# A change to a kernel

A Trainium2 kernel in Tile for eight cores. Each change is traced through the code before it is run; then its result is given, and at the end why.

## The inputs

From the reference program:

~~~python
D_MODEL = 1024
BATCH = 1
SEQ = 1024
DEPTH = 1
MIX_WIDTH = D_MODEL
POOL_CH = D_MODEL // 4
POOL_GROUPS = 4
POOL_GROUP_DIM = POOL_CH // POOL_GROUPS
POOL_WINDOWS = (2, 4, 8, 16)
CONV_CH = D_MODEL // 4
DW_CONV_LEN = 31
MEM_TOKENS = 256
MEM_HEADS = 4
MEM_CH = D_MODEL // 2
MEM_HEAD_DIM = MEM_CH // MEM_HEADS
IN_PROJ_WIDTH = POOL_CH + 2 * CONV_CH + MEM_CH
N_EXPERTS = 64
TOP_K = 8
EXPERT_DIM = D_MODEL // 4
SHARED_DIM = D_MODEL // 4
ROUTED_SCALE = 2.5
MOE_BLOCK = 128
LN_EPS = 1e-5
DEEPNORM_ALPHA = float((2 * DEPTH) ** 0.25)
DEEPNORM_BETA = float((8 * DEPTH) ** -0.25)
kernel_name = "hymba_pool_conformer_memattn_moe_deepnorm"
_drawn_inputs = setup_float32
def setup_float32(seed: int = 0) -> dict:
    key = jax.random.key(0)
    ks = jax.random.split(key, 26)
    f32 = jnp.float32
    nrm = lambda k, shape, scale: jax.random.normal(k, shape, f32) * scale
    L = DEPTH
    return {
        "x": nrm(ks[0], (BATCH, SEQ, D_MODEL), 1.0),
        "mem": nrm(ks[1], (BATCH, MEM_TOKENS, D_MODEL), 1.0),
        "w_in": nrm(ks[2], (L, D_MODEL, IN_PROJ_WIDTH), D_MODEL ** -0.5),
        "w_pool": nrm(ks[3], (L, POOL_GROUPS, POOL_GROUP_DIM, POOL_GROUP_DIM), POOL_GROUP_DIM ** -0.5),
        "pool_scale": 1.0 + nrm(ks[4], (L, POOL_CH), 0.02),
        "w_dw": nrm(ks[5], (L, DW_CONV_LEN, CONV_CH), DW_CONV_LEN ** -0.5),
        "b_dw": nrm(ks[6], (L, CONV_CH), 0.02),
        "conv_norm_g": 1.0 + nrm(ks[7], (L, CONV_CH), 0.02),
        "conv_norm_b": nrm(ks[8], (L, CONV_CH), 0.02),
        "w_kv": nrm(ks[9], (L, D_MODEL, 2 * MEM_CH), D_MODEL ** -0.5),
        "w_out": nrm(ks[10], (L, MIX_WIDTH, D_MODEL), MIX_WIDTH ** -0.5 * DEEPNORM_BETA),
        "ln1_g": 1.0 + nrm(ks[11], (L, D_MODEL), 0.02),
        "ln1_b": nrm(ks[12], (L, D_MODEL), 0.02),
        "w_router": nrm(ks[13], (L, D_MODEL, N_EXPERTS), D_MODEL ** -0.5),
        "router_bias": nrm(ks[14], (L, N_EXPERTS), 0.01),
        "w_gate": nrm(ks[15], (L, N_EXPERTS, D_MODEL, EXPERT_DIM), D_MODEL ** -0.5),
        "w_up": nrm(ks[16], (L, N_EXPERTS, D_MODEL, EXPERT_DIM), D_MODEL ** -0.5),
        "w_down": nrm(ks[17], (L, N_EXPERTS, EXPERT_DIM, D_MODEL), EXPERT_DIM ** -0.5 * DEEPNORM_BETA),
        "w_gate_sh": nrm(ks[18], (L, D_MODEL, SHARED_DIM), D_MODEL ** -0.5),
        "w_up_sh": nrm(ks[19], (L, D_MODEL, SHARED_DIM), D_MODEL ** -0.5),
        "w_down_sh": nrm(ks[20], (L, SHARED_DIM, D_MODEL), SHARED_DIM ** -0.5 * DEEPNORM_BETA),
        "ln2_g": 1.0 + nrm(ks[21], (L, D_MODEL), 0.02),
        "ln2_b": nrm(ks[22], (L, D_MODEL), 0.02),
        "mem_norm_g": 1.0 + nrm(ks[23], (D_MODEL,), 0.02),
        "mem_norm_b": nrm(ks[24], (D_MODEL,), 0.02),
    }
def setup_float32(seed=0):
    import zlib
    import numpy as np
    out = dict(_drawn_inputs(seed))
    spreads = {}
    factors = {'pool_scale': 10.256,
     'b_dw': 3.132,
     'conv_norm_g': 12.042,
     'conv_norm_b': 11.91,
     'ln2_g': 20.662,
     'ln2_b': 21.341,
     'mem_norm_g': 8.0,
     'mem_norm_b': 10.68}
    for name, (base, spread) in spreads.items():
        noise = np.random.default_rng([zlib.crc32(name.encode()), seed]).standard_normal(out[name].shape)
        drawn = base * np.exp(spread * noise) if base else spread * noise
        out[name] = __import__('jax').numpy.asarray(drawn.astype(out[name].dtype))
    for name, factor in factors.items():
        out[name] = (out[name] * factor).astype(out[name].dtype)
    return out
def setup_inputs():
    return {k: jnp.asarray(v).astype(jnp.bfloat16) for k, v in setup_float32(0).items()}
~~~

## The kernel

This version passes the check below. Parts that the changes do not touch are left out, as marked.

~~~python
import numpy as np
import ml_dtypes
import concourse.bass as bass
from concourse import mybir
F32 = mybir.dt.float32
F16 = mybir.dt.float16
BF = mybir.dt.bfloat16
U32 = mybir.dt.uint32
I32 = mybir.dt.int32
ALU = mybir.AluOpType
ACTF = mybir.ActivationFunctionType
AX = mybir.AxisListType
ALL8 = ("core_a", "core_b", "hbm")
# ... lines 14 to 35 stand in the diff
        t0 = 128 * c
        for g, w in enumerate((2, 4, 8, 16)):
            lo = w // 2
            hi = w - 1 - lo
            for t in range(128):
                a, b = max(t0 + t - lo, 0), min(t0 + t + hi + 1, 1024)
                for s in range(a, b):
                    v = 1.0 / (b - a) - (1.0 if s == t0 + t else 0.0)
                    r = s - t0
                    if 0 <= r < 128:
                        p16[c, r, g * 128 + t] = v
                    elif r < 0:
                        p16[c, r + 16, 512 + g * 128 + t] = v
                    else:
                        p16[c, r - 128 + 16, 512 + g * 128 + t] = v
        for j in range(8):
            p16[c, 8 * c + j, 1024 + j] = 1.0
        p32[c, 0:16, 0] = 0.0 if c == 0 else 1.0
# ... lines 54 to 60 stand in the diff
    return c16, p16, p32, cbf
def kernel(tc, ins, outs):
    nc = tc.nc
    x, mem = ins["x"], ins["mem"]
    out = outs[0]
    V, S, G, T, SP = nc.vector, nc.scalar, nc.gpsimd, nc.tensor, nc.sync
    c16n, p16n, p32n, cbfn = _consts()
    c16d = nc.inline_tensor(c16n)
# ... lines 69 to 71 left out
    pid = SP.partition_id()
    from contextlib import ExitStack
    with ExitStack() as es:
        dram = es.enter_context(tc.tile_pool(name="dram", bufs=1, space=bass.MemoryType.DRAM))
        cp = es.enter_context(tc.sbuf_pool(name="cp", bufs=1))
        wp = es.enter_context(tc.sbuf_pool(name="wp", bufs=1))
        pt = es.enter_context(tc.psum_pool(name="pt", bufs=2))
        pm = es.enter_context(tc.psum_pool(name="pm", bufs=3))
        pa = es.enter_context(tc.psum_pool(name="pa", bufs=3))
        def PT(shape, dt=F16):
            return pt.tile(shape, dt, name="t", tag="t")
        def PM(shape, dt=F32):
            return pm.tile(shape, dt, name="m", tag="m")
# ... lines 85 to 91 stand in the diff
        p32 = cp.tile([128, 16], F32, name="p32")
        x1 = cp.tile([128, 1024], F16, name="x1")
        zero = cp.tile([128, 1024], BF, name="zero")
        pw = cp.tile([128, 4], F32, name="pw")
        wg_e = wp.tile([128, 6, 8, 512], BF, name="wg_e")
        wd_e = wp.tile([128, 6, 2, 1024], BF, name="wd_e")
        wg_s = wp.tile([128, 8, 512], BF, name="wg_s")
        wd_s = wp.tile([128, 2, 1024], BF, name="wd_s")
        hTs = cp.tile([128, 2, 128], F16, name="hTs")
# ... lines 101 to 107 stand in the diff
        V.memset(pw[:], -0.5)
        def rstd_of(dst, var_ap, n):
            G.tensor_tensor(dst, var_ap, pw[:, 0:n], ALU.pow)
# ... lines 111 to 118 stand in the diff
            m1 = mstk.enter_context(tc.sbuf_pool(name="m1", bufs=1))
            mem_sb = m1.tile([128, 2, 1024], BF, name="mem_sb")
            wkv = m1.tile([128, 8, 128], BF, name="wkv")
            x_sb = ap.tile([128, 1024], BF, name="x_sb")
            xh = ap.tile([32, 1024], BF, name="xh")
            wout = ap.tile([128, 8, 1024], BF, name="wout")
            wdw = ap.tile([31, 256], BF, name="wdw")
            bdw = ap.tile([1, 256], BF, name="bdw")
            cng = ap.tile([128, 256], BF, name="cng")
            cnb = ap.tile([128, 256], BF, name="cnb")
            wpl = ap.tile([128, 2, 128], BF, name="wpl")
            ln1g = ap.tile([128, 1024], BF, name="ln1g")
            ln1b = ap.tile([128, 1024], BF, name="ln1b")
# ... lines 132 to 237 stand in the diff
                inc = cc.remote_dma_broadcast_einops(kvg[:], kvs[:], remote_sem=cc.sems[0], repeat="R p f -> S p R f")
                cc.wait_inc(cc.sems[0], inc, acquire=[kvg[:]])
            mstk.close()
            astk = ExitStack()
            a2 = astk.enter_context(tc.sbuf_pool(name="a2", bufs=1, reuse_waits="tile"))
            xT = ap.tile([128, 8, 160], BF, name="xT")
            xhT = ap.tile([128, 8, 32], BF, name="xhT")
            V.tensor_scalar(xh[:], xh[:], p32[0:32, 0:1], None, ALU.mult)
# ... lines 246 to 252 stand in the diff
            V.tensor_copy(xT[:, :, 0:16], ps[:, :, 0:16])
            V.tensor_copy(xT[:, :, 144:160], ps[:, :, 16:32])
            S.copy(xhT[:], ps[:])
            wps = PT([128, 2, 32], BF)
            for ct in range(2):
                T.transpose(wps[:, ct, 0:31], wdw[:, ct * 128:(ct + 1) * 128], ibf[0:31, 0:31])
            wdT = ap.tile([128, 2, 32], F32, name="wdT")
# ... lines 260 to 266 stand in the diff
                vg = PM([128, 160])
                for k in range(8):
                    T.matmul(vg[:], win[:, k, 512 + ct * 128:640 + ct * 128], xT[:, k, :], start=(k == 0), stop=(k == 7))
                for k in range(8):
                    T.matmul(va[:], win[:, k, 256 + ct * 128:384 + ct * 128], xT[:, k, :], start=(k == 0), stop=(k == 7))
                th = ap.tile([128, 160], F32, name="th", tag="th", bufs=2)
                S.activation(th[:], vg[:], ACTF.Tanh, scale=0.5)
                V.scalar_tensor_tensor(glu[:, ct, :], th[:], 1.0, va[:], ALU.add, ALU.mult)
            cv = PA([128, 256])
            for ct in range(2):
# ... lines 277 to 280 left out
            mxT = ap.tile([128, 8, 128], F16, name="mxT")
            def ln_stats(src_list, name):
                st6 = ap.tile([128, len(src_list), 6], F32, name="st6" + name)
                mv = ap.tile([128, 4], F32, name="mv" + name)
# ... lines 285 to 290 left out
            mv = ln_stats([cv[:]], "c")
# ... lines 292 to 298 left out
            ps = PT([128, 2, 128])
# ... lines 300 to 304 left out
            up = PM([128, 256])
# ... lines 306 to 312 left out
            dps = PM([128, 4, 128])
            for g in range(4):
                c0 = (g // 2) * 128
                T.matmul(dps[:, g, :], uo[:, c0:c0 + 128], p16[:, g * 128:(g + 1) * 128], start=True, stop=False)
                T.matmul(dps[:, g, :], uh[:, c0:c0 + 128], p16[0:32, 512 + g * 128:640 + g * 128], start=False, stop=True)
            dT = ap.tile([128, 2, 128], F16, name="dT")
            for g in range(4):
                r0 = 64 * (g % 2)
                S.copy(dT[r0:r0 + 64, g // 2, :], dps[r0:r0 + 64, g, :])
            yp = PM([128, 2, 128])
# ... lines 323 to 329 stand in the diff
                    T.matmul(qps[:, h, :], win[:, k, 768 + h * 128:896 + h * 128], xT[:, k, 16:144], start=(k == 0), stop=(k == 7))
            qh = ap.tile([128, 4, 128], F16, name="qh")
            ql = ap.tile([128, 4, 128], F16, name="ql")
            S.copy(qh[:], qps[:])
            V.tensor_tensor(ql[:], qps[:], qh[:], ALU.subtract)
            vsb = a2.tile([128, 4, 2, 128], F16, name="vsb")
            ps = PT([128, 8, 128])
            for h in range(4):
# ... lines 338 to 341 left out
            nm = ap.tile([128, 4], F32, name="nm")
# ... lines 343 to 347 left out
            for hp in range(2):
# ... lines 349 to 361 left out
                for hh in range(2):
                    h = 2 * hp + hh
                    V.tensor_scalar(pn[:, h, :], pe[:, h, :], rden[:, h:h + 1], None, ALU.mult)
                ps = PT([128, 4, 128])
                for hh in range(2):
                    for t in range(2):
                        T.transpose(ps[:, 2 * hh + t, :], pn[:, 2 * hp + hh, 128 * t:128 * t + 128], ident)
                V.tensor_copy(pTs[:, 2 * hp:2 * hp + 2], ps[:].rearrange("p (h t) d -> p h t d", h=2))
            ops = PM([128, 4, 128])
            for h in range(4):
# ... lines 372 to 377 stand in the diff
                for c in range(8):
                    T.matmul(mp[:], mxT[:, c, :], wout[:, c, n * 512:(n + 1) * 512], start=(c == 0), stop=(c == 7))
# ... lines 380 to 386 stand in the diff
                x1T = a2.tile([128, 8, 128], F16, name="x1T")
# ... lines 388 to 394 stand in the diff
                rt = a2.tile([128, 6, 64], F32, name="rt")
                rs_ = a2.tile([128, 12], F32, name="rs_")
                gt = a2.tile([128, 64], F16, name="gt")
                S.activation(rt[:, 0, :], lg[:], ACTF.Tanh, scale=0.5)
                V.tensor_scalar(rt[:, 1, :], rt[:, 0, :], 0.5, 0.5, ALU.mult, ALU.add)
                V.tensor_tensor(rt[:, 2, :], rt[:, 1, :], rb[:], ALU.add)
                V.max(rs_[:, 0:8], rt[:, 2, :])
                V.match_replace(rt[:, 3, :], rs_[:, 0:8], rt[:, 2, :], -1e30)
                V.tensor_tensor(rt[:, 4, :], rt[:, 2, :], rt[:, 3, :], ALU.not_equal)
# ... lines 404 to 409 stand in the diff
                V.tensor_copy(gTs[:], ps[:])
# ... lines 411 to 416 stand in the diff
            sg = a2.tile([128, 256], F32, name="sg")
            hs = a2.tile([128, 256], F16, name="hs")
            S.activation(sg[:], gu[:, 0:256], ACTF.Silu)
            V.tensor_tensor(hs[:], sg[:], gu[:, 256:512], ALU.mult)
            ps = PT([128, 2, 128])
            for t in range(2):
                T.transpose(ps[:, t, :], hs[:, t * 128:(t + 1) * 128], ident)
            V.tensor_copy(hTs[:], ps[:])
            astk.close()
# ... lines 426 to 535 stand in the diff
                V.tensor_copy(cnt[:, 2:3], stp[:])
                dj = bp.tile([64, NX], F32, name="dj")
                aj = bp.tile([64, NX], F32, name="aj")
                b1 = bp.tile([64, NX], F16, name="b1")
                V.tensor_scalar(dj[:], p32[0:64, 1:1 + NX], cnt[:, 2:3], None, ALU.subtract)
# ... lines 541 to 586 stand in the diff
                inc = cc.remote_dma_broadcast_einops(rec[:], part[0:1024, :], remote_sem=cc.sems[0], rearrange="R (S p) f -> S p R f")
                cc.wait_inc(cc.sems[0], inc, acquire=[rec[:]])
            r2 = fp.tile([128, 1024], F32, name="r2")
            for n in range(2):
                f = PA([128, 512])
                for t in range(2):
                    T.matmul(f[:], hTs[:, t, :], wd_s[:, t, n * 512:(n + 1) * 512], start=(t == 0), stop=False)
                for r in range(8):
                    T.matmul(f[:], ibf, rec[:, r, n * 512:(n + 1) * 512], start=False, stop=(r == 7))
                V.scalar_tensor_tensor(r2[:, n * 512:(n + 1) * 512], x1[:, n * 512:(n + 1) * 512], ALPHA, f[:], ALU.mult, ALU.add)
            st6 = fp.tile([128, 2, 6], F32, name="st6f")
            mv = fp.tile([128, 4], F32, name="mvf")
# ... lines 599 to 607 left out
            with tc.collective(replica_groups=GROUPS, shared_outs=[oall[:]], sems=1) as cc:
                inc = cc.remote_dma_broadcast_einops(oall[:], ob[:], remote_sem=cc.sems[0], repeat="R p f -> S p R f")
                cc.wait_inc(cc.sems[0], inc, acquire=[oall[:]])
            SP.dma_start(out=out[0].rearrange("(r p) f -> p r f", p=128), in_=oall[:])
~~~

## The check

Each version is built for the chip and then run in the instruction-level simulator with its race detector on. The run must end, and the outputs must be finite and agree with the reference within bounds. A version can fail by a data race, a semaphore race, a deadlock, NaN or inf, wrong values, a read of memory that it has not written, or a refusal by the build. The simulator fills memory that was never written with NaN and refuses most reads of bytes that still belong to an earlier tile. Tile gives a tile its slot at its first write; tiles of one tag take their slots in the order in which the code first writes them, while other ready work may be reordered; a deadlock over slots is found when the kernel is built.

## Change 1, to the kernel above

~~~diff
--- before.py
+++ after.py
@@ -14,22 +14,21 @@
 GROUPS = [list(range(8))]
 ALPHA = float(2 ** 0.25)
 EPS = 1e-5
-CAP = 192
-HC = 96
-NX = 6
+CAP = 128
+NX = 8
 NP = 8 + NX
 def input_shard_spec():
     return {"w_kv": (None, None, ALL8)}
 def _consts():
     c16 = np.zeros((128, 544), np.float16)
     c16[:, 0:128] = np.eye(128)
-    c16[:, 128:320] = np.arange(CAP)[None, :] + 1
+    c16[:, 128:256] = np.arange(CAP)[None, :] + 1
     c16[:, 320:448] = CAP
     c16[0:64, 448:512] = np.triu(np.ones((64, 64)), 1)
     c16[0:64, 512] = np.arange(64)
     c16[:, 513] = 1.0
     c16[:, 520:528] = np.arange(8)[None, :] * 128 + np.arange(128)[:, None] + 1
-    c16[:, 528:533] = (np.arange(5)[None, :] + 1) * CAP
+    c16[:, 528:535] = (np.arange(7)[None, :] + 1) * CAP
     p16 = np.zeros((8, 128, 1032), np.float16)
     p32 = np.zeros((8, 128, 16), np.float32)
     for c in range(8):
@@ -54,7 +53,6 @@
         p32[c, 16:32, 0] = 0.0 if c == 7 else 1.0
         p32[c, :, 1:9] = 8 * np.arange(8)[None, :] + c
         p32[c, :, 9] = 1024 + np.arange(128) + 1
-        p32[c, :, 10] = 1024 + HC + np.arange(128) + 1
     cbf = np.zeros((128, 256), ml_dtypes.bfloat16)
     cbf[:, 0:128] = np.eye(128)
     cbf[:, 128:256] = 1.0
@@ -85,7 +83,7 @@
         def PA(shape, dt=F32):
             return pa.tile(shape, dt, name="a", tag="a")
         xall = dram.tile([1024, 1024], F16, name="xall")
-        part = dram.tile([1216, 1024], BF, name="part")
+        part = dram.tile([1152, 1024], BF, name="part")
         c16 = cp.tile([128, 544], F16, name="c16")
         cbf = cp.tile([128, 256], BF, name="cbf")
         p16 = cp.tile([128, 1032], F16, name="p16")
@@ -101,7 +99,7 @@
         ln2g = cp.tile([128, 1024], BF, name="ln2g")
         ln2b = cp.tile([128, 1024], BF, name="ln2b")
         ident = c16[:, 0:128]
-        iota1 = c16[:, 128:320]
+        iota1 = c16[:, 128:256]
         ibf = cbf[:, 0:128]
         onesbf = cbf[:, 128:256]
         V.memset(zero[:], 0.0)
@@ -111,8 +109,8 @@
         with tc.sbuf_pool(name="ap", bufs=1) as ap:
             win = ap.tile([128, 8, 1280], BF, name="win")
             diag = ap.tile([128, 2, 31, 128], BF, name="diag")
-            vecs = ap.tile([32, 128], BF, name="vecs")
-            vT = ap.tile([128, 32], BF, name="vT")
+            vecs = ap.tile([2, 128], BF, name="vecs")
+            vT = ap.tile([128, 2], BF, name="vT")
             kvg = ap.tile([128, 8, 512], F16, name="kvg")
             kvs = ap.tile([128, 512], F16, name="kvs")
             mstk = ExitStack()
@@ -132,106 +130,124 @@
             wr = ap.tile([128, 8, 64], BF, name="wr")
             rb = ap.tile([128, 64], BF, name="rb")
             V.memset(vecs[:], 0.0)
+            rows = wg_e[0:1, 5, :, :].rearrange("p k c -> p (k c)").rearrange("p (i f) -> p i f", i=4)
+            gbm = ap.tile([128, 2, 8], BF, name="gbm")
             V.memset(wpl[:], 0.0)
+            wgd = ins["w_gate"][0].rearrange("e (k p) c -> p e k c", p=128)
+            wud = ins["w_up"][0].rearrange("e (k p) c -> p e k c", p=128)
+            wdd = ins["w_down"][0].rearrange("e (k p) c -> p e k c", p=128)
+            thr = SP.alloc_register("thr")
+            landed = []
+            def paced(out_, in_, probe):
+                if len(landed) >= 3:
+                    SP.reg_load(thr, landed[-3])
+                SP.dma_start(out=out_, in_=in_)
+                landed.append(probe.bitcast(I32))
+            def load_expert(ev, wgt, wdt):
+                paced(wgt[:, :, 0:256], wgd[:, bass.ds(ev, 1), :, :].rearrange("p o k c -> p (o k) c"), wgt[0:1, 0, 0:2])
+                paced(wgt[:, :, 256:512], wud[:, bass.ds(ev, 1), :, :].rearrange("p o k c -> p (o k) c"), wgt[0:1, 0, 256:258])
+                paced(wdt, wdd[:, bass.ds(ev, 1), :, :].rearrange("p o k c -> p (o k) c"), wdt[0:1, 0, 0:2])
+            def zeros(i):
+                n = 2 if i < 4 else 1
+                SP.dma_start(out=part[256 * i:256 * i + 128 * n, :].rearrange("(a p) f -> p a f", p=128),
+                             in_=zero[:].unsqueeze(1).to_broadcast([128, n, 1024]))
+            win_v = ins["w_in"][0].rearrange("(k p) c -> p k c", p=128)
+            wout_v = ins["w_out"][0].rearrange("(k p) c -> p k c", p=128)
+            sp_order = ExitStack()
+            sp_order.enter_context(tc.manual_schedule(engines={mybir.EngineType.SP}))
+            SP.dma_start(out=mem_sb[:], in_=mem[0].rearrange("(t p) d -> p t d", p=128))
             SP.dma_start(out=cbf[:], in_=cbfd[:, :])
-            SP.dma_start(out=mem_sb[:], in_=mem[0].rearrange("(t p) d -> p t d", p=128))
-            SP.dma_start(out=vecs[0:8, :], in_=ins["mem_norm_g"][:].rearrange("(k p) -> k p", p=128))
-            SP.dma_start(out=vecs[8:16, :], in_=ins["mem_norm_b"][:].rearrange("(k p) -> k p", p=128))
-            SP.dma_start(out=vecs[16:18, :], in_=ins["pool_scale"][0].rearrange("(k p) -> k p", p=128))
-            SP.dma_start(out=wkv[:], in_=ins["w_kv"][0].rearrange("(k p) c -> p k c", p=128))
+            SP.dma_start(out=wkv[:], in_=ins["w_kv"][0].rearrange("(p k) c -> p k c", k=8))
+            SP.dma_start(out=gbm[:, 0, :], in_=ins["mem_norm_g"][:].rearrange("(p k) -> p k", k=8))
+            SP.dma_start(out=gbm[:, 1, :], in_=ins["mem_norm_b"][:].rearrange("(p k) -> p k", k=8))
             SP.dma_start(out=wdw[:], in_=ins["w_dw"][0])
             SP.dma_start(out=x_sb[:], in_=x[0, bass.ds(pid * 128, 128), :])
             SP.dma_start(out=xh[0:16, :], in_=x[0, bass.ds((pid * 128 + 1008) % 1024, 16), :])
             SP.dma_start(out=xh[16:32, :], in_=x[0, bass.ds((pid * 128 + 128) % 1024, 16), :])
             SP.dma_start(out=p32[:], in_=p32d[bass.ds(pid, 1), :, :].rearrange("o p f -> p (o f)"))
+            paced(win[:, :, 256:768], win_v[:, :, 256:768], win[0:1, 0, 256:258])
+            SP.dma_start(out=vecs[:], in_=ins["pool_scale"][0].rearrange("(k p) -> k p", p=128))
+            paced(win[:, :, 768:1280], win_v[:, :, 768:1280], win[0:1, 0, 768:770])
             SP.dma_start(out=c16[:], in_=c16d[:, :])
-            win_v = ins["w_in"][0].rearrange("(k p) c -> p k c", p=128)
-            SP.dma_start(out=win[:, :, 256:768], in_=win_v[:, :, 256:768])
-            SP.dma_start(out=win[:, :, 0:256], in_=win_v[:, :, 0:256])
-            SP.dma_start(out=win[:, :, 768:1280], in_=win_v[:, :, 768:1280])
+            paced(win[:, :, 0:256], win_v[:, :, 0:256], win[0:1, 0, 0:2])
+            SP.dma_start(out=bdw[:], in_=ins["b_dw"][0:1, :])
+            SP.dma_start(out=cng[:], in_=ins["conv_norm_g"][0:1, :].to_broadcast([128, 256]))
+            SP.dma_start(out=cnb[:], in_=ins["conv_norm_b"][0:1, :].to_broadcast([128, 256]))
             SP.dma_start(out=p16[:], in_=p16d[bass.ds(pid, 1), :, :].rearrange("o p f -> p (o f)"))
-            SP.dma_start(out=bdw[:], in_=ins["b_dw"][0:1, :])
             for g in range(4):
                 r0 = 64 * (g % 2)
                 SP.dma_start(out=wpl[r0:r0 + 64, g // 2, r0:r0 + 64], in_=ins["w_pool"][0, g])
-            SP.dma_start(out=cng[:], in_=ins["conv_norm_g"][0:1, :].to_broadcast([128, 256]))
-            SP.dma_start(out=cnb[:], in_=ins["conv_norm_b"][0:1, :].to_broadcast([128, 256]))
-            SP.dma_start(out=wout[:], in_=ins["w_out"][0].rearrange("(k p) c -> p k c", p=128))
-            SP.dma_start(out=ln1g[:], in_=ins["ln1_g"][0:1, :].to_broadcast([128, 1024]))
-            SP.dma_start(out=ln1b[:], in_=ins["ln1_b"][0:1, :].to_broadcast([128, 1024]))
+            for c in range(4):
+                paced(wout[:, 2 * c:2 * c + 2, :], wout_v[:, 2 * c:2 * c + 2, :], wout[0:1, 2 * c, 0:2])
+            for i, nm in enumerate(("ln1_g", "ln1_b", "ln2_g", "ln2_b")):
+                SP.dma_start(out=rows[:, i, :], in_=ins[nm][0:1, :])
             SP.dma_start(out=wr[:], in_=ins["w_router"][0].rearrange("(k p) c -> p k c", p=128))
             SP.dma_start(out=rb[:], in_=ins["router_bias"][0:1, :].to_broadcast([128, 64]))
-            SP.dma_start(out=wg_s[:, :, 0:256], in_=ins["w_gate_sh"][0].rearrange("(k p) c -> p k c", p=128))
-            SP.dma_start(out=wg_s[:, :, 256:512], in_=ins["w_up_sh"][0].rearrange("(k p) c -> p k c", p=128))
-            SP.dma_start(out=wd_s[:], in_=ins["w_down_sh"][0].rearrange("(k p) c -> p k c", p=128))
-            wgd = ins["w_gate"][0].rearrange("e (k p) c -> p e k c", p=128)
-            wud = ins["w_up"][0].rearrange("e (k p) c -> p e k c", p=128)
-            wdd = ins["w_down"][0].rearrange("e (k p) c -> p e k c", p=128)
-            def load_expert(ev, wgt, wdt):
-                SP.dma_start(out=wgt[:, :, 0:256], in_=wgd[:, bass.ds(ev, 1), :, :].rearrange("p o k c -> p (o k) c"))
-                SP.dma_start(out=wgt[:, :, 256:512], in_=wud[:, bass.ds(ev, 1), :, :].rearrange("p o k c -> p (o k) c"))
-                SP.dma_start(out=wdt, in_=wdd[:, bass.ds(ev, 1), :, :].rearrange("p o k c -> p (o k) c"))
-            for e in range(6):
-                load_expert(pid * 8 + e, wg_e[:, e], wd_e[:, e])
-                if e == 0:
-                    for i in range(4):
-                        SP.dma_start(out=part[256 * i:256 * (i + 1), :].rearrange("(a p) f -> p a f", p=128), in_=zero[:].unsqueeze(1).to_broadcast([128, 2, 1024]))
-                    SP.dma_start(out=part[1024:1152, :], in_=zero[:])
-                    SP.dma_start(out=part[1152:1216, :], in_=zero[0:64, :])
-            SP.dma_start(out=ln2g[:], in_=ins["ln2_g"][0:1, :].to_broadcast([128, 1024]))
-            SP.dma_start(out=ln2b[:], in_=ins["ln2_b"][0:1, :].to_broadcast([128, 1024]))
-            vps = PT([128, 32], BF)
-            T.transpose(vps[:], vecs[:], ibf[0:32, 0:32])
+            paced(wg_s[:, :, 0:256], ins["w_gate_sh"][0].rearrange("(k p) c -> p k c", p=128), wg_s[0:1, 0, 0:2])
+            paced(wg_s[:, :, 256:512], ins["w_up_sh"][0].rearrange("(k p) c -> p k c", p=128), wg_s[0:1, 0, 256:258])
+            paced(wd_s[:], ins["w_down_sh"][0].rearrange("(k p) c -> p k c", p=128), wd_s[0:1, 0, 0:2])
+            load_expert(pid * 8, wg_e[:, 0], wd_e[:, 0])
+            load_expert(pid * 8 + 1, wg_e[:, 1], wd_e[:, 1])
+            gtbits = cp.tile([1, 1], I32, name="gtbits")
+            sp_order.close()
+            vps = PT([128, 2], BF)
+            T.transpose(vps[:], vecs[:], ibf[0:2, 0:2])
             V.tensor_copy(vT[:], vps[:])
             memT = m1.tile([128, 8, 256], BF, name="memT")
-            sq = m1.tile([128, 8, 256], F16, name="sq")
+            prod = m1.tile([128, 8, 128], F32, name="prod")
+            gwh = m1.tile([128, 8, 128], F16, name="gwh")
+            gwl = m1.tile([128, 8, 128], F16, name="gwl")
             for q in range(2):
                 ps = PT([128, 4, 256], BF)
                 for k in range(4):
                     for t in range(2):
                         T.transpose(ps[:, k, 128 * t:128 * t + 128],
-                                    mem_sb[:, t, (4 * q + k) * 128:(4 * q + k + 1) * 128], ibf)
-                V.tensor_copy(memT[:, 4 * q:4 * q + 4, :], ps[:])
-                S.activation(sq[:, 4 * q:4 * q + 4, :], ps[:], ACTF.Square, scale=1.0 / 16.0)
-            prod = m1.tile([128, 8, 128], F32, name="prod")
-            gwh = m1.tile([128, 8, 128], F16, name="gwh")
-            gwl = m1.tile([128, 8, 128], F16, name="gwl")
-            V.tensor_tensor(prod[:], wkv[:], vT[:, 0:8].unsqueeze(2).to_broadcast([128, 8, 128]), ALU.mult)
-            V.tensor_copy(gwh[:], prod[:])
-            V.tensor_tensor(gwl[:], prod[:], gwh[:], ALU.subtract)
+                                    mem_sb[:, t, :].rearrange("p (d k) -> p k d", k=8)[:, 4 * q + k, :], ibf)
+                S.copy(memT[:, 4 * q:4 * q + 4, :], ps[:])
+            for q, E_ in enumerate((V, G)):
+                qs = slice(4 * q, 4 * q + 4)
+                E_.tensor_tensor(prod[:, qs, :], wkv[:, qs, :], gbm[:, 0, qs].unsqueeze(2).to_broadcast([128, 4, 128]), ALU.mult)
+                E_.tensor_copy(gwh[:, qs, :], prod[:, qs, :])
+                E_.tensor_tensor(gwl[:, qs, :], prod[:, qs, :], gwh[:, qs, :], ALU.subtract)
+            stm = m1.tile([128, 2, 2, 6], F32, name="stm")
+            mvm = m1.tile([128, 2, 4], F32, name="mvm")
+            dgm = m1.tile([128, 4, 128], F32, name="dgm")
+            onef = m1.tile([128, 128], F32, name="onef")
+            idf = m1.tile([128, 128], F32, name="idf")
+            V.tensor_copy(onef[:], onesbf)
+            V.tensor_copy(idf[:], ibf)
+            for t in range(2):
+                for n in range(2):
+                    V.bn_stats(stm[:, t, n, :], mem_sb[:, t, n * 512:(n + 1) * 512])
+                V.bn_aggr(mvm[:, t, 0:2], stm[:, t].rearrange("p a b -> p (a b)"))
+            V.tensor_scalar(mvm[:, :, 2], mvm[:, :, 1], EPS, None, ALU.add)
+            rstd_of(mvm[:, :, 3], mvm[:, :, 2], 2)
+            for t in range(2):
+                V.tensor_scalar(dgm[:, t, :], idf[:], mvm[:, t, 0:1], None, ALU.mult)
+                V.tensor_scalar(dgm[:, 2 + t, :], idf[:], mvm[:, t, 3:4], None, ALU.mult)
             st = PM([128, 512])
-            for k in range(8):
-                T.matmul(st[:, 0:256], onesbf, memT[:, k, :], start=(k == 0), stop=(k == 7))
-            for k in range(8):
-                T.matmul(st[:, 256:512], onesbf, sq[:, k, :], start=(k == 0), stop=(k == 7))
+            for i in range(4):
+                T.matmul(st[:, i * 128:(i + 1) * 128], onef[:], dgm[:, i, :], start=True, stop=True)
             cb = PM([128, 2])
+            kvp = PM([128, 256])
             for k in range(8):
                 T.matmul(cb[:, 0:1], gwh[:, k, :], onesbf[:, 0:1], start=(k == 0), stop=False)
             for k in range(8):
                 T.matmul(cb[:, 0:1], gwl[:, k, :], onesbf[:, 0:1], start=False, stop=(k == 7))
             for k in range(8):
-                T.matmul(cb[:, 1:2], wkv[:, k, :], vT[:, 8 + k:9 + k], start=(k == 0), stop=(k == 7))
-            kvp = PM([128, 256])
+                T.matmul(cb[:, 1:2], wkv[:, k, :], gbm[:, 1, k:k + 1], start=(k == 0), stop=(k == 7))
             for k in range(8):
                 T.matmul(kvp[:], gwh[:, k, :], memT[:, k, :], start=(k == 0), stop=False)
             for k in range(8):
                 T.matmul(kvp[:], gwl[:, k, :], memT[:, k, :], start=False, stop=(k == 7))
-            mu = m1.tile([128, 256], F32, name="mu")
-            msq = m1.tile([128, 256], F32, name="msq")
-            var = m1.tile([128, 256], F32, name="var")
-            rsm = var
+            t0 = m1.tile([128, 256], F32, name="t0")
+            t1 = m1.tile([128, 256], F32, name="t1")
             cbs = ap.tile([128, 2], F32, name="cbs")
-            V.tensor_scalar(mu[:], st[:, 0:256], 1.0 / 1024, None, ALU.mult)
-            V.tensor_tensor(msq[:], mu[:], mu[:], ALU.mult)
-            V.scalar_tensor_tensor(var[:], st[:, 256:512], 0.25, msq[:], ALU.mult, ALU.subtract)
-            V.tensor_scalar(var[:], var[:], 0.0, EPS, ALU.max, ALU.add)
-            S.activation(var[:], var[:], ACTF.Sqrt)
-            V.reciprocal(rsm[:], var[:])
             V.tensor_scalar(cbs[:, 0:1], cb[:, 0:1], -1.0, None, ALU.mult)
             V.tensor_copy(cbs[:, 1:2], cb[:, 1:2])
-            t1 = msq
-            V.scalar_tensor_tensor(t1[:], mu[:], cbs[:, 0:1], kvp[:], ALU.mult, ALU.add)
-            V.tensor_tensor(t1[:], t1[:], rsm[:], ALU.mult)
+            V.tensor_scalar(t0[:], st[:, 0:256], cbs[:, 0:1], None, ALU.mult)
+            V.tensor_tensor(t1[:], kvp[:], t0[:], ALU.add)
+            V.tensor_tensor(t1[:], st[:, 256:512], t1[:], ALU.mult)
             V.tensor_scalar(kvs[:, 0:256], t1[:], cbs[:, 1:2], None, ALU.add)
             V.scalar_tensor_tensor(kvs[:, 256:512], t1[:], cbs[:, 1:2], kvs[:, 0:256], ALU.add, ALU.subtract)
             with tc.collective(replica_groups=GROUPS, shared_outs=[kvg[:]], sems=1) as cc:
@@ -246,7 +262,7 @@
             ps = PT([128, 8, 128], BF)
             for k in range(8):
                 T.transpose(ps[:, k, :], x_sb[:, k * 128:(k + 1) * 128], ibf)
-            V.tensor_copy(xT[:, :, 16:144], ps[:])
+            S.copy(xT[:, :, 16:144], ps[:])
             ps = PT([128, 8, 32], BF)
             for k in range(8):
                 T.transpose(ps[:, k, :], xh[:, k * 128:(k + 1) * 128], ibf[0:32, 0:32])
@@ -260,7 +276,12 @@
             V.tensor_scalar(wdT[:, :, 0:31], wps[:, :, 0:31], 0.5, None, ALU.mult)
             for ct in range(2):
                 for k in range(31):
-                    V.tensor_scalar(diag[:, ct, k, :], ibf, wdT[:, ct, k:k + 1], None, ALU.mult)
+                    if k % 3 == 0:
+                        V.tensor_scalar(diag[:, ct, k, :], ibf, wdT[:, ct, k:k + 1], None, ALU.mult)
+                    elif k % 3 == 1:
+                        S.activation(diag[:, ct, k, :], ibf, ACTF.Copy, scale=wdT[:, ct, k:k + 1])
+                    else:
+                        G.tensor_scalar(diag[:, ct, k, :], ibf, wdT[:, ct, k:k + 1], None, ALU.mult)
             glu = ap.tile([128, 2, 160], F16, name="glu")
             for ct in range(2):
                 va = PM([128, 160])
@@ -323,7 +344,7 @@
             for c in range(2):
                 T.matmul(yp[:, c, :], wpl[:, c, :], dT[:, c, :], start=True, stop=True)
             for c in range(2):
-                V.tensor_scalar(mxT[:, c, :], yp[:, c, :], vT[:, 16 + c:17 + c], None, ALU.mult)
+                V.tensor_scalar(mxT[:, c, :], yp[:, c, :], vT[:, c:c + 1], None, ALU.mult)
             qps = PM([128, 4, 128])
             for h in range(4):
                 for k in range(8):
@@ -372,6 +393,11 @@
                 for t in range(2):
                     T.matmul(ops[:, h, :], vsb[:, h, t, :], pTs[:, h, t, :], start=(t == 0), stop=(t == 1))
             S.copy(mxT[:, 4:8, :], ops[:])
+            for i, t_ in enumerate((ln1g, ln1b, ln2g, ln2b)):
+                for n in range(2):
+                    bps = PA([128, 512])
+                    T.matmul(bps[:], onesbf[0:1, :], rows[:, i, n * 512:(n + 1) * 512], start=True, stop=True)
+                    S.copy(t_[:, n * 512:(n + 1) * 512], bps[:])
             r1 = a2.tile([128, 1024], F32, name="r1")
             for n in range(2):
                 mp = PA([128, 512])
@@ -380,7 +406,9 @@
                 V.scalar_tensor_tensor(r1[:, n * 512:(n + 1) * 512], x_sb[:, n * 512:(n + 1) * 512], ALPHA, mp[:], ALU.mult, ALU.add)
             mv = ln_stats([r1[:, 0:512], r1[:, 512:1024]], "1")
             V.scalar_tensor_tensor(r1[:], r1[:], mv[:, 0:1], ln1g[:], ALU.subtract, ALU.mult)
-            V.scalar_tensor_tensor(x1[:], r1[:], mv[:, 3:4], ln1b[:], ALU.mult, ALU.add)
+            for n in range(2):
+                hs_ = slice(n * 512, (n + 1) * 512)
+                V.scalar_tensor_tensor(x1[:, hs_], r1[:, hs_], mv[:, 3:4], ln1b[:, hs_], ALU.mult, ALU.add)
             gTa = cp.tile([64, 8, 128], F16, name="gTa")
             with tc.collective(replica_groups=GROUPS, shared_outs=[xall[:], gTa[:]], sems=2) as cc:
                 inc1 = cc.remote_dma_broadcast_einops(xall[:], x1[:], remote_sem=cc.sems[0], repeat="R p f -> S (R p) f")
@@ -388,7 +416,8 @@
                 ps = PT([128, 8, 128])
                 for k in range(8):
                     T.transpose(ps[:, k, :], x1[:, k * 128:(k + 1) * 128], ident)
-                S.copy(x1T[:], ps[:])
+                S.copy(x1T[:, 0:4, :], ps[:, 0:4, :])
+                V.tensor_copy(x1T[:, 4:8, :], ps[:, 4:8, :])
                 lg = PM([128, 64])
                 for k in range(8):
                     T.matmul(lg[:], x1T[:, k, :], wr[:, k, :], start=(k == 0), stop=(k == 7))
@@ -404,6 +433,7 @@
                 V.scalar_tensor_tensor(rt[:, 5, :], rt[:, 1, :], 1.0, rt[:, 4, :], ALU.mult, ALU.mult, accum_out=rs_[:, 8:9])
                 V.reciprocal(rs_[:, 9:10], rs_[:, 8:9])
                 V.tensor_scalar(gt[:], rt[:, 5, :], rs_[:, 9:10], 2.5, ALU.mult, ALU.mult)
+                V.tensor_copy(gtbits[:], rs_[0:1, 9:10])
                 ps = PT([64, 128])
                 T.transpose(ps[:], gt[:], ident)
                 gTs = a2.tile([64, 128], F16, name="gTs")
@@ -411,6 +441,13 @@
                 inc2 = cc.remote_dma_broadcast_einops(gTa[:], gTs[:], remote_sem=cc.sems[1], repeat="R e t -> S e R t")
                 cc.wait_inc(cc.sems[1], inc2, acquire=[gTa[:]])
                 cc.wait_inc(cc.sems[0], inc1, acquire=[xall[:]])
+            with tc.manual_schedule(engines={mybir.EngineType.SP}):
+                SP.reg_load(thr, gtbits[:])
+                for e in range(2, 6):
+                    load_expert(pid * 8 + e, wg_e[:, e], wd_e[:, e])
+                    if e == 2:
+                        for i in range(5):
+                            zeros(i)
             gu = PM([128, 512])
             for k in range(8):
                 T.matmul(gu[:], x1T[:, k, :], wg_s[:, k, :], start=(k == 0), stop=(k == 7))
@@ -426,110 +463,93 @@
         with ExitStack() as bs:
             bp = bs.enter_context(tc.sbuf_pool(name="bp", bufs=1, reuse_waits="tile"))
             b2 = bs.enter_context(tc.sbuf_pool(name="b2", bufs=2, reuse_waits="tile"))
+            b3 = bs.enter_context(tc.sbuf_pool(name="b3", bufs=3, reuse_waits="tile"))
             b6 = bs.enter_context(tc.sbuf_pool(name="b6", bufs=6, reuse_waits="tile"))
             b4 = bs.enter_context(tc.sbuf_pool(name="b4", bufs=4, reuse_waits="tile"))
             wg_f = bp.tile([128, 2, 8, 512], BF, name="wg_f")
             wd_f = bp.tile([128, 2, 2, 1024], BF, name="wd_f")
-            for e in range(2):
-                load_expert(pid * 8 + 6 + e, wg_f[:, e], wd_f[:, e])
             gflat = gTa[:].rearrange("e r t -> e (r t)")
             mask = bp.tile([64, 1024], F16, name="mask")
             incl = bp.tile([64, 1024], F16, name="incl")
             P1 = bp.tile([64, 1024], F16, name="P1")
-            V.tensor_scalar(mask[:], gflat, 0.0, None, ALU.is_gt)
-            V.tensor_tensor_scan(incl[:], mask[:], mask[:], 0.0, ALU.add, ALU.max)
-            V.tensor_tensor(P1[:], incl[:], mask[:], ALU.mult)
             sel = bp.tile([64, NP], F16, name="sel")
-            V.tensor_copy(sel[:, 0:8], p16[0:64, 1024:1032])
             Psel = bp.tile([128, 8, NP], F32, name="Psel")
             TG = bp.tile([128, 8, NP, 2], F16, name="TG")
-            V.tensor_copy(TG[:, :, :, 0], c16[:, 520:528].unsqueeze(2).to_broadcast([128, 8, NP]))
+            ejs = bp.tile([1, NX + 1], I32, name="ejs")
             def tables(lo, hi):
-                n = hi - lo
-                psl = PM([128, 8, 2, n])
+                psl = PM([128, 8, 2, hi - lo])
                 for tt in range(8):
                     T.matmul(psl[:, tt, 0, :], P1[:, tt * 128:(tt + 1) * 128], sel[:, lo:hi], start=True, stop=True)
                     T.matmul(psl[:, tt, 1, :], gTa[:, tt, :], sel[:, lo:hi], start=True, stop=True)
                 return psl
-            psl = tables(0, 8)
-            V.tensor_copy(Psel[:, :, 0:8], psl[:, :, 0, :])
-            V.tensor_copy(TG[:, :, 0:8, 1], psl[:, :, 1, :])
-            def index(i):
+            def onehot(i):
                 R = b2.tile([128, 8, CAP], F16, name="R")
                 for tt in range(8):
                     V.tensor_scalar(R[:, tt, :], iota1, Psel[:, tt, i:i + 1], None, ALU.is_equal)
-                tb = PM([HC, 2, 2])
-                for c in range(2):
-                    for tt in range(8):
-                        T.matmul(tb[:, c, :], R[:, tt, c * HC:(c + 1) * HC], TG[:, tt, i, :], start=(tt == 0), stop=(tt == 7))
-                gi = b6.tile([HC, 2], U32, name="gi")
-                si = b6.tile([HC, 2], U32, name="si")
-                zf = b6.tile([HC, 4], F32, name="zf")
-                V.tensor_scalar(gi[:], tb[:, :, 0], -1.0, 0.0, ALU.add, ALU.max)
-                V.scalar_tensor_tensor(zf[:, 0:2], tb[:, :, 0], 0.0, p32[0:HC, 9:11], ALU.is_equal, ALU.mult)
-                V.scalar_tensor_tensor(si[:], tb[:, :, 0], -1.0, zf[:, 0:2], ALU.add, ALU.add)
-                V.tensor_copy(zf[:, 2:4], tb[:, :, 1])
-                xg = []
-                for c in range(2):
-                    xc = b4.tile([HC, 1024], F16, name="xg%d" % c)
-                    G.indirect_dma_start(out=xc[:], out_offset=None, in_=xall[:, :],
-                                         in_offset=bass.IndirectOffsetOnAxis(ap=gi[:, c:c + 1], axis=0))
-                    xg.append(xc)
+                return R
+            def index(i, R):
+                tb = PM([CAP, 2])
+                for tt in range(8):
+                    T.matmul(tb[:], R[:, tt, :], TG[:, tt, i, :], start=(tt == 0), stop=(tt == 7))
+                gi = b6.tile([CAP, 1], U32, name="gi")
+                si = b6.tile([CAP, 1], U32, name="si")
+                zf = b6.tile([CAP, 2], F32, name="zf")
+                V.tensor_scalar(gi[:], tb[:, 0:1], -1.0, 0.0, ALU.add, ALU.max)
+                V.tensor_scalar(zf[:, 0:1], tb[:, 0:1], 0.0, p32[:, 9:10], ALU.is_equal, ALU.mult)
+                V.scalar_tensor_tensor(si[:], tb[:, 0:1], -1.0, zf[:, 0:1], ALU.add, ALU.add)
+                V.tensor_copy(zf[:, 1:2], tb[:, 1:2])
+                xg = b4.tile([CAP, 1024], F16, name="xg")
+                G.indirect_dma_start(out=xg[:], out_offset=None, in_=xall[:, :],
+                                     in_offset=bass.IndirectOffsetOnAxis(ap=gi[:, 0:1], axis=0))
                 return xg, si, zf
             def weights(i):
                 if i < 6:
                     return wg_e[:, i], wd_e[:, i]
                 if i < 8:
                     return wg_f[:, i - 6], wd_f[:, i - 6]
-                wgt = b2.tile([128, 8, 512], BF, name="wgx")
-                wdt = b2.tile([128, 2, 1024], BF, name="wdx")
+                wgt = b3.tile([128, 8, 512], BF, name="wgx")
+                wdt = b3.tile([128, 2, 1024], BF, name="wdx")
                 load_expert(SP.value_load(ejs[0:1, i - 8:i - 7], min_val=0, max_val=63), wgt, wdt[:])
                 return wgt[:], wdt[:]
             def xpose(xg):
-                xgT = b2.tile([128, 8, 2, HC], F16, name="xgT")
-                for q in range(2):
-                    ps = PT([128, 4, 2, HC])
-                    for k in range(4):
-                        for c in range(2):
-                            T.transpose(ps[:, k, c, :], xg[c][:, (4 * q + k) * 128:(4 * q + k + 1) * 128], ident[0:HC, 0:HC])
-                    S.copy(xgT[:, 4 * q:4 * q + 4], ps[:])
+                ps = PT([128, 8, CAP])
+                for k in range(8):
+                    T.transpose(ps[:, k, :], xg[:, k * 128:(k + 1) * 128], ident)
+                xgT = b2.tile([128, 8, CAP], F16, name="xgT")
+                S.copy(xgT[:], ps[:])
                 return xgT
             def hidden(xgT, wg):
-                xf = xgT[:].rearrange("p k c n -> p k (c n)")
                 gp = PM([128, 2, CAP])
                 up = PM([128, 2, CAP])
                 for j in range(2):
                     for k in range(8):
-                        T.matmul(gp[:, j, :], wg[:, k, j * 128:(j + 1) * 128], xf[:, k, :], start=(k == 0), stop=(k == 7))
+                        T.matmul(gp[:, j, :], wg[:, k, j * 128:(j + 1) * 128], xgT[:, k, :], start=(k == 0), stop=(k == 7))
                 sg = b2.tile([128, 2, CAP], F32, name="sg")
                 S.activation(sg[:], gp[:], ACTF.Silu)
                 for j in range(2):
                     for k in range(8):
-                        T.matmul(up[:, j, :], wg[:, k, 256 + j * 128:384 + j * 128], xf[:, k, :], start=(k == 0), stop=(k == 7))
+                        T.matmul(up[:, j, :], wg[:, k, 256 + j * 128:384 + j * 128], xgT[:, k, :], start=(k == 0), stop=(k == 7))
                 hT = b2.tile([128, 2, CAP], BF, name="hT")
                 V.tensor_tensor(hT[:], sg[:], up[:], ALU.mult)
                 return hT
-            prev = []
             def down(hT, wd, zf, si):
-                cur = []
-                for c in range(2):
-                    y = b4.tile([HC, 1024], BF, name="y%d" % c)
-                    for n in range(2):
-                        yp = PA([HC, 512])
-                        for t in range(2):
-                            T.matmul(yp[:], hT[:, t, c * HC:(c + 1) * HC], wd[:, t, n * 512:(n + 1) * 512], start=(t == 0), stop=(t == 1))
-                        if n == 0:
-                            V.tensor_scalar(y[:, 0:512], yp[:], zf[:, 2 + c:3 + c], None, ALU.mult)
-                        else:
-                            S.activation(y[:, 512:1024], yp[:], ACTF.Copy, scale=zf[:, 2 + c:3 + c])
-                    G.indirect_dma_start(out=part[:, :], out_offset=bass.IndirectOffsetOnAxis(ap=si[:, c:c + 1], axis=0),
-                                         in_=y[:], in_offset=None, compute_op=ALU.add)
+                y = b3.tile([CAP, 1024], BF, name="y")
+                for n in range(2):
+                    yp = PA([CAP, 512])
+                    for t in range(2):
+                        T.matmul(yp[:], hT[:, t, :], wd[:, t, n * 512:(n + 1) * 512], start=(t == 0), stop=(t == 1))
+                    if n == 0:
+                        V.tensor_scalar(y[:, 0:512], yp[:], zf[:, 1:2], None, ALU.mult)
+                    else:
+                        S.activation(y[:, 512:1024], yp[:], ACTF.Copy, scale=zf[:, 1:2])
+                G.indirect_dma_start(out=part[:, :], out_offset=bass.IndirectOffsetOnAxis(ap=si[:, 0:1], axis=0),
+                                     in_=y[:], in_offset=None, compute_op=ALU.add)
             def extras():
                 cnt = bp.tile([64, 4], F32, name="cnt")
                 kk = bp.tile([64, 8], F32, name="kk")
                 xe = bp.tile([64, 1], F16, name="xe")
                 V.tensor_copy(cnt[:, 0:1], incl[:, 1023:1024])
-                V.tensor_scalar(kk[:, 0:5], c16[0:64, 528:533], cnt[:, 0:1], 0.0, ALU.is_lt, ALU.add, accum_out=cnt[:, 1:2])
+                V.tensor_scalar(kk[:, 0:7], c16[0:64, 528:535], cnt[:, 0:1], 0.0, ALU.is_lt, ALU.add, accum_out=cnt[:, 1:2])
                 V.tensor_copy(xe[:], cnt[:, 1:2])
                 stp = PM([64, 1])
                 T.matmul(stp[:], c16[0:64, 448:512], xe[:], start=True, stop=True)
@@ -541,46 +561,57 @@
                 V.tensor_scalar(aj[:], dj[:], 0.0, None, ALU.is_ge)
                 V.scalar_tensor_tensor(sel[:, 8:NP], dj[:], cnt[:, 1:2], aj[:], ALU.is_lt, ALU.mult)
                 V.scalar_tensor_tensor(b1[:], dj[:], 1.0, sel[:, 8:NP], ALU.add, ALU.mult)
-                bjp = PM([128, 16])
+                bjp = PM([128, 2 * NX + 1])
                 T.matmul(bjp[:, 0:NX], c16[0:64, 320:448], b1[:], start=True, stop=True)
-                T.matmul(bjp[0:1, 8:8 + NX], c16[0:64, 512:513], sel[:, 8:NP], start=True, stop=True)
-                T.matmul(bjp[0:1, 14:15], c16[0:64, 513:514], xe[:], start=True, stop=True)
-                ejs = bp.tile([1, 8], I32, name="ejs")
+                T.matmul(bjp[0:1, NX:2 * NX], c16[0:64, 512:513], sel[:, 8:NP], start=True, stop=True)
+                T.matmul(bjp[0:1, 2 * NX:2 * NX + 1], c16[0:64, 513:514], xe[:], start=True, stop=True)
                 bjs = bp.tile([128, NX], F32, name="bjs")
-                V.tensor_copy(ejs[:, 0:7], bjp[0:1, 8:15])
+                V.tensor_copy(ejs[:], bjp[0:1, NX:2 * NX + 1])
                 V.tensor_copy(bjs[:], bjp[:, 0:NX])
                 psl = tables(8, NP)
                 V.tensor_tensor(Psel[:, :, 8:NP], psl[:, :, 0, :], bjs[:].unsqueeze(1).to_broadcast([128, 8, NX]), ALU.subtract)
                 V.tensor_copy(TG[:, :, 8:NP, 1], psl[:, :, 1, :])
-                return ejs
             ET = mybir.EngineType
-            with tc.manual_schedule(engines={ET.PE, ET.Pool, ET.DVE, ET.Activation}):
-                NF = 9
-                tabs = [index(0), index(1)]
-                ejs = extras()
-                tabs.append(index(2))
+            with tc.manual_schedule(engines={ET.PE, ET.Pool, ET.DVE, ET.Activation, ET.SP}):
+                NF = 12
+                V.tensor_copy(sel[:, 0:8], p16[0:64, 1024:1032])
+                V.tensor_copy(TG[:, :, :, 0], c16[:, 520:528].unsqueeze(2).to_broadcast([128, 8, NP]))
+                V.tensor_scalar(mask[:], gflat, 0.0, None, ALU.is_gt)
+                V.tensor_tensor_scan(incl[:], mask[:], mask[:], 0.0, ALU.add, ALU.max)
+                V.tensor_tensor(P1[:], incl[:], mask[:], ALU.mult)
+                psl = tables(0, 8)
+                V.tensor_copy(Psel[:, :, 0:8], psl[:, :, 0, :])
+                V.tensor_copy(TG[:, :, 0:8, 1], psl[:, :, 1, :])
+                tabs = [index(0, onehot(0))]
+                tabs.append(index(1, onehot(1)))
+                extras()
+                tabs.append(index(2, onehot(2)))
+                for e in range(2):
+                    load_expert(pid * 8 + 6 + e, wg_f[:, e], wd_f[:, e])
                 xT_ = xpose(tabs[0][0])
                 wdp = hp = None
                 for i in range(NF):
                     wg, wd = weights(i)
                     nx = xpose(tabs[i + 1][0]) if i + 1 < NF else None
+                    R = onehot(i + 3) if i + 3 < NF else None
                     h = hidden(xT_, wg)
-                    if i + 3 < NF:
-                        tabs.append(index(i + 3))
+                    if R is not None:
+                        tabs.append(index(i + 3, R))
                     if i:
                         down(hp, wdp, tabs[i - 1][2], tabs[i - 1][1])
                     xT_, hp, wdp = nx, h, wd
                 down(hp, wdp, tabs[NF - 1][2], tabs[NF - 1][1])
-            nxr = nc.values_load(ejs[0:1, 6:7], min_val=0, max_val=48)
+            nxr = nc.values_load(ejs[0:1, NX:NX + 1], min_val=0, max_val=64)
             def more(j):
                 if j >= NX:
                     return
                 with tc.If(nxr > 8 * j):
-                    xg, si, zf = index(8 + j)
+                    landed.clear()
+                    xg, si, zf = index(8 + j, onehot(8 + j))
                     wg, wd = weights(8 + j)
                     down(hidden(xpose(xg), wg), wd, zf, si)
                     more(j + 1)
-            more(1)
+            more(NF - 8)
         with tc.sbuf_pool(name="fp", bufs=1) as fp:
             rec = fp.tile([128, 8, 1024], BF, name="rec")
             with tc.collective(replica_groups=GROUPS, shared_outs=[rec[:]], sems=1) as cc:
~~~

### Trace

1. The diff in order:
   - Constants: CAP 128, NX 8, NP 16. `iota1` is 128 wide, there are seven thresholds, and p32 column 10 is dropped.
   - `part` shrinks to 1152 rows.
   - `vecs`/`vT` are now [2,128]/[128,2]. `rows` is a view of `wg_e` slot 5, and `gbm` is new.
   - SP loads are paced by `SP.reg_load(thr, landed[-3])` under a fixed SP order.
   - Memory norm: feature permutation, `bn_stats`, diagonal fp32 matmuls into `st`. `diag` is split over three engines.
   - LN rows are broadcast by PE through PA.
   - `x1T` evacuation is split. `gtbits` gates experts 2 to 5 and `zeros`.
   - MoE: one 128-row block per expert, NF 12, pool b3, SP in the manual order, `more(4)`.

2. Does the new feature order agree everywhere? `wkv` and `gbm` use `(p k)` with k=8, so partition p, plane k holds feature 8p+k. `"p (d k) -> p k d"` picks columns 8d+k, and the transpose puts feature 8d+k on partition d. For p=0,k=0 it is feature 0; p=64,k=3 gives 515; p=127,k=7 gives 1023. Both operands match, so the contraction is the same sum.

3. Does `st` hold mean and rstd? Columns 0:256 get ones.T @ diag(mean) for t=0,1, and 256:512 get diag(rstd). Each is 128 fp32 columns in one 2 KiB bank, and each group is a single matmul, so clearing of bits cannot hurt a partial sum. Then t1 = (kvp − mu·cb0)·rstd, the old formula. Each VectorE instruction takes one PSUM tensor only: `kvp` with `t0`, then `st` with `t1`. `st`, `cb` and `kvp` are three PM tiles for three slots.

4. `cb` opens column 1 with start=True after both loops over column 0 have ended. Column 0 receives no later matmul, so its sum stands.

5. GpSimd's new operands: `prod`, `gwh`, `gwl`, `wkv`, `gbm`, `diag`, `ibf`, `wdT` are all SBUF. None is PSUM, which the Trainium skill's PSUM page forbids to GpSimd. `rstd_of` gets [128,2] operands and `pw[:, 0:2]` out of four initialised columns.

6. Is `rows` overwritten too early? It has 8·512 = 4096 = 4·1024 elements, and the four DMAs fill all of it. Eight K=1 matmuls read it into PA and S writes `ln1g`, `ln1b`, `ln2g`, `ln2b`. `load_expert` for e=5 writes the same tile later in the code, under the name `wg_e`, so the write after read is tracked. Early loads touch slots 0 and 1 only. PA goes round three slots, each emptied by `S.copy` before reuse.

7. Can pacing hang SP? Call 4 reads `landed[0]`, the probe of call 1, whose DMA was already issued; every read looks three calls back. In the early region the destinations are fresh or wait on memsets. `reg_load(thr, gtbits[:])` waits on `V.tensor_copy(gtbits[:], rs_[0:1, 9:10])`, which needs `wr`, `rb` and `wout`, all issued earlier in the SP order. Nothing that leads to `gtbits` needs experts 2 to 5. Probes are two bf16 read as one 32-bit word, at even columns, inside bytes those DMAs write.

8. Does a probe ever read a recycled tile? At e=2 the first probe is the gate of expert 1, in `wg_e`. Extra i=9 probes the first wgx, i=11 the third. The fourth wgx at i=11 takes slot 0, released after `down` of block 8, issued at i=9. The probe of block 8's gate came before, at i=9. Under `more`, `landed.clear()` leaves at most three entries per arm: calls see lengths 0, 1, 2 and no load is made from a tile of another arm.

9. `part`: zeros i=0..3 cover 256 rows each, and i=4 covers 1024:1152. An empty slot p scatters to −1+1025+p = 1024+p, at most 1151, unique within one DMA. The skill's DMA page loses repeated indices within a DMA; here none repeat. Between blocks the rows can repeat, and that page says an accumulate must wait for the earlier one; all name the tile `part`, so tracked dependences order them, after the zeros too.

10. Tables: position 1..128 matches `iota1` for base blocks. An extra subtracts 128·(dj+1); position 129 becomes 1. An unselected token gives 0 or −128 and matches nothing. Thresholds 128..896 cover 1024 tokens. Extras are numbered 8j+c, eight j, hence 64; sum of ceil(n/128)−1 over 8192 routed pairs is at most 64. `ejs` takes bjp columns 8:17, nine values: eight ids and the total at index NX. All are written by matmuls, ids on partition 0.

11. Loop slots. Before the loop: `index` 0, 1, extras, 2. At i=0 `onehot(3)` precedes `hidden`, then `index(3)`. R has two slots; `onehot(4)` needs R(2), read by PE before the loop. xg(i+3) reuses the slot of xg(i−1), whose transposes were issued in an earlier trip. zf/si have six slots; block i+3 replaces i−3, whose `down` was at trip i−2. At i=8, R is `onehot(11)`; at 9 to 11 none. PM in `extras`: stp, bjp, psl in three slots, earlier holders read by V before. No wait points forward in PE, V or Pool order. SP at i=8 waits for `ejs`, produced before the loop.

12. `more(4)` runs when total > 32, and the static blocks cover j=0..3, so no extra is skipped or doubled.

13. Banks: xpose writes [128,8,128] F16 = 2 KiB, one bank. `x1T` halves are read by S and V from one bank; the PSUM page makes simultaneous reads collide, but Tile serializes two engines on one bank of a tile. The `yp` pieces lie in separate PA tiles.

14. Space in the MoE phase: cp about 14.5 KiB, wp 84, bp about 32, b2 11, b3 42, b4 8, rest 1, about 193 KiB of 208. m1 loses `sq` and three 1 KiB tiles and gains about 4.5 KiB, a net fall; cp and ap grow by tens of bytes.

15. `vT[:, c:c + 1]` now indexes the two pool columns that `vecs` holds, both written by the DMA before the transpose.

16. The riskiest access is `rows` in `wg_e` slot 5, closed by the tracked overlap between its matmuls and the e=5 load, with the SP gate on `gtbits` second. Lines 277 to 304 and the values-load internals are not all printed, but nothing printed depends on a change there. The forecast is a pass.

Verdict before the run: it passes the check (chance of passing: 83 in 100).

### Result

The version passed the check.

## Why change 1 passed

A near version deadlocked:

~~~text
concourse.bass_interp.DeadlockException: Deadlock detected!
Tile wgx_2256 (needed by I-2226, BassTileConditionalBlock from kernel.py::598) is waiting for a slot of tag 'wgx' (without tag= or offset=, a tile's tag is its name) of pool 'b3' (bufs=3); only 2 of that tag's slots are held (by wgx_2024, wgx_2148), but this control-flow block can't start until as many are free as its body uses.
If the tiles on a line above must be live at the same time, raise bufs= for their tag or give some of them another tag.
Core 0, ins I-2946, BassTileRelease from test.py::544 deadlocked waiting for instruction I-2269, InstTensorLoad from kernel.py::143 to complete in instruction I-2946
[cut]
~~~

From that version to this one (the hunks that bear on the fault; 5 others are left out):

~~~diff
--- before.py
+++ after.py
@@ -597,4 +607,5 @@
                     return
                 with tc.If(nxr > 8 * j):
+                    landed.clear()
                     xg, si, zf = index(8 + j, onehot(8 + j))
                     wg, wd = weights(8 + j)
~~~

The easiest place to break is the tail of conditional blocks. `paced` runs `SP.reg_load(thr, landed[-3])` once `landed` holds three entries, and Tile counts that load as a reader of the probed tile.

Without `landed.clear()`, the first `weights(8 + j)` in an arm probes the gate half and then the up half of the preceding `wgx`, a tile made outside that arm. That tile can be released only after a load inside the block. The message adds the deciding rule: the block "can't start until as many are free as its body uses".

The near version deadlocked at such a block. Block I-2226 waits for slots of tag `wgx`, of which wgx_2024 and wgx_2148 hold two. A BassTileRelease, I-2946, waits for I-2269, an InstTensorLoad numbered inside the block; in the passing version line 143 is `SP.reg_load(thr, landed[-3])`. The message does not name the tile that I-2946 releases, but the arm's first two such loads read the preceding `wgx`.

With the line, an arm's three calls see lengths 0, 1 and 2, so none loads a register and no outer tile gains a reader there. A nested arm clears again. The static trips probe the previous block's tile too, but no block has to start there and `b3` gives three slots.

The build found the deadlock, so no program came out.

On a chip. No chip run of this version is shown, and a pass in the simulator leaves that open.

The trace in hindsight. The forecast was right; step 8 decided it with "calls see lengths 0, 1, 2", though it asked about recycled tiles, not a release held by a block that cannot start. Step 16 named `rows` as riskiest instead.
False details:
- Step 8, "released after `down` of block 8": `down` reads `wdx`. `wgx` is read last by `hidden(8)` on PE at trip 8 and by the probes of trip 9.
- Step 10, "gives 0 or −128": a selected extra subtracts 128·(dj+1), so down to −896 with dj up to 6. It still matches nothing.
- Step 14, "gains about 4.5 KiB": the new tiles total 5248 bytes, 5.1 KiB, against 7168 lost; still a net fall. Nor does `ap` grow: `gbm` adds 32 bytes and `vT` falls from 64 bytes to 4.

The result settles the slot and space doubts for the build. Step 16 admits unprinted lines.

To carry over. When a helper keeps handles to earlier tiles and reads them on later calls, check the calls made inside a conditional block: a read there of a tile from outside delays that tile's release until the block runs, while a nested block can be waiting for free slots of the same tag.
